# A change to a kernel

A Trainium2 kernel in raw Bass. Each change is traced through the code before it is run; then its result is given, and at the end why.

## The inputs

From the reference program:

~~~python
D_MODEL = 1024
BATCH = 1
SEQ = 512
DEPTH = 2
N_MIXERS = 2
N_A_LAYERS = (DEPTH + 1) // 2
N_B_LAYERS = DEPTH // 2
HG_EXPAND = 128
HG_HEADS = D_MODEL // HG_EXPAND
HG_KDIM = HG_EXPAND
HG_VDIM = D_MODEL // HG_HEADS
HG_CHUNK = 32
ATT_HEAD_DIM = 128
ATT_HEADS = D_MODEL // ATT_HEAD_DIM
DILATED_GROUPS = ((128, 1), (512, 4), (2048, 16))
N_GROUPS = len(DILATED_GROUPS)
ATT_QKV_COLS = N_GROUPS * 3 * ATT_HEADS * ATT_HEAD_DIM
ROPE_THETA = 500000.0
ROPE_DIM = ATT_HEAD_DIM // 4
D_FF = -(-(8 * D_MODEL) // (3 * 256)) * 256
NORM_EPS = 1e-6
ATT_HEADS_2 = 8
ATT_KV_HEADS = 2
ATT_HEAD_DIM_2 = 64
ATT_GROUP = ATT_HEADS_2 // ATT_KV_HEADS
WINDOW = 128
ATT_BLOCK = 128
ROPE_DIM_2 = ATT_HEAD_DIM_2 // 4
M_HEADS = 4
M_QK_DIM = 64
M_V_DIM = 128
M_CHUNK = 64
D_FF_2 = 4 * D_MODEL
EPS = 1e-6
ATT_Q_W = ATT_HEADS_2 * ATT_HEAD_DIM_2
ATT_KV_W = ATT_KV_HEADS * ATT_HEAD_DIM_2
M_QK_W = M_HEADS * M_QK_DIM
M_V_W = M_HEADS * M_V_DIM
D_IN = sum(IN_WIDTHS)
def setup_inputs(seed=0):
    out = dict(first_inputs(seed))
    for name, value in second_inputs(seed + 1).items():
        if name != "x":
            out[name + "_2"] = value
    return out
def setup_inputs(seed=0):
    import zlib
    import numpy as np
    out = dict(_drawn_inputs(seed))
    spreads = {}
    factors = {'norm_mix_2': 6.487,
     'att_q_norm_2': 8.0,
     'att_k_norm_2': 8.0,
     'att_sinks_2': 34.363,
     'm_head_norm_2': 8.0,
     'norm_ffn_2': 3.713}
    for name, (base, spread) in spreads.items():
        noise = np.random.default_rng([zlib.crc32(name.encode()), seed]).standard_normal(out[name].shape)
        drawn = base * np.exp(spread * noise) if base else spread * noise
        out[name] = jnp.asarray(drawn.astype(out[name].dtype))
    for name, factor in factors.items():
        out[name] = (out[name] * factor).astype(out[name].dtype)
    return out
~~~

## The kernel

This version passes the check below. Parts that the changes do not touch are left out, as marked.

~~~python
import concourse.bass as bass
import numpy as np
from concourse import mybir
from contextlib import ExitStack
F32 = mybir.dt.float32
F32R = mybir.dt.float32r
BF16 = mybir.dt.bfloat16
U16 = mybir.dt.uint16
I32 = mybir.dt.int32
ACT = mybir.ActivationFunctionType
ALU = mybir.AluOpType
AX = mybir.AxisListType.X
P = 128
# ... lines 14 to 16 left out
TB = S // P
# ... lines 18 to 26 left out
M_HEADS, M_CHUNK, M_DK = 4, 64, 64
# ... lines 28 to 33 left out
def constants():
# ... lines 35 to 48 left out
    q8 = np.zeros((P, 2))
    q8[:64, 0] = q8[64:, 1] = M_DK ** -0.5
    f["q8"] = q8
# ... lines 52 to 60 left out
    sel4 = np.zeros((P, M_HEADS, P))
    for h in range(M_HEADS):
# ... lines 63 to 69 left out
    tok = (4 * a_[None, :] + r_[:, None]).reshape(-1)
    qt, qa = tok[:, None], np.tile(a_, 4)[:, None]
# ... lines 72 to 88 left out
    at, where = 0, {}
# ... lines 90 to 93 left out
class Counts:
    def __init__(self, eng):
        self.eng, self.seen, self.given = eng, {}, {}
    def take(self, sem, n=1):
        self.seen[sem] = self.seen.get(sem, 0) + n
        self.eng.wait_ge(sem, self.seen[sem])
# ... lines 100 to 103 left out
    def give(self, ins, sem, n=1):
        ins.then_inc(sem, n)
        self.given[sem] = self.given.get(sem, 0) + n
    def made(self, sem, n):
        self.given[sem] = self.given.get(sem, 0) + n
    def own(self, sem):
        self.eng.wait_ge(sem, self.given[sem])
# ... lines 111 to 146 left out
def build(nc, a, out, where1, where2, where3, stop=None):
# ... lines 148 to 156 left out
    with ctx:
# ... lines 158 to 166 left out
        tmp = sb("tmp", [P, 8, S])
# ... lines 168 to 172 left out
        rstd, gbias = last_columns[:, 0:3 * TB].rearrange("p (a j) -> p a j", a=3), last_columns[0:M_HEADS, 12:16]
# ... lines 174 to 191 left out
        with ExitStack() as room:
            gate = sb("gate", [P, 16, S], F32, room)
            with ExitStack() as sub:
                z_km, z_vm = sb("z_km", [P, TB, 256], F32, sub), sb("z_vm", [P, TB, M_HEADS, P + 1], F32, sub)
                z_om, z_if = sb("z_om", [P, 4, S], F32, sub), sb("z_if", [M_HEADS, 2, S], F32, sub)
                srow = sb("srow", [M_HEADS, 8, 8], F32, sub)
# ... lines 198 to 201 left out
                with ExitStack() as sub2:
                    m_state = sb("m_state", [P, 7, P + 1], F32, sub2)
# ... lines 204 to 214 left out
        row = [cosT[0:M_HEADS, :], masks[0:M_HEADS, 2 * S:4 * S].bitcast(F32), sinT[0:M_HEADS, :],
               masks[0:M_HEADS, 0:2 * S].bitcast(F32)]
        decay_row, sdiag = sinT[64:64 + M_HEADS, :], srow[:, 0:M_HEADS, :]
        MAX_HI, MAX_LO, DECAY_HI, DECAY_LO = (slice(32 * i, 32 * i + M_HEADS) for i in range(4))
        mcol, sinks_neg = mod[:, 0:80], mod[:, 80:96]
        z_qm = yT[:, 6:8, :]
        G = ctx.enter_context(nc.psum_tensor("G", [P, 4, 512], F32))
        X = ctx.enter_context(nc.psum_tensor("X", [P, 4, 512], F32))
# ... lines 223 to 230 left out
        st = {k: sem("start_" + k) for k in ("columns", "columns_copied", "cond", "bounds", "std", "rstd", "x_transposed", "x_normed", "normed_transposed",
# ... lines 232 to 239 left out
        s_part, s_first, s_acc, s_mix = sem("half_tile_summed"), sem("first_square_ready"), sem("first_squares_added"), sem("mix_ready")
        s_h, s_n, s_uhi, s_u = sem("h_tile_ready"), sem("normed_tile_ready"), sem("u_hi_ready"), sem("u_ready")
        s_silu, s_ff, s_fhi, s_fr = sem("silu_ready"), sem("hidden_ready"), sem("hidden_hi_ready"), sem("hidden_split")
        d2p, d2a = sem("dve_made_for_pe"), sem("dve_made_for_act")
        a2d, a2p = sem("act_made_for_dve"), sem("act_made_for_pe")
        p2d, p2a = sem("pe_made_for_dve"), sem("pe_made_for_act")
        hs = {k: sem("hgrn_" + k) for k in ("logs", "sums", "decays", "ready", "scores", "masked", "k_end", "k_end_transposed", "k_end_copied", "updates",
# ... lines 247 to 253 stand in the diff
        at = {k: sem("attention_" + k) for k in ("rotated", "scores", "maximum", "weights", "transposed", "copied",
                                                 "output", "scaled", "output_transposed", "done")}
        s_rope1, s_back, s_res, s_out = sem("first_rope_done"), sem("result_transposed"), sem("result_ready"), sem("result_written")
        c1 = lambda k: con1[:, where1[k][0]:where1[k][1]]
        ident, ones, halves, freq, sign, q8 = (c1(k) for k in ("ident", "ones", "half", "freq", "sign", "q8"))
        mk = lambda k, lo, hi: masks[:, where3[k][0] + lo:where3[k][0] + hi].bitcast(BF16)
        identb = mk("identb", 0, P)
# ... lines 261 to 265 left out
        out_view = X[:, 2:4, :].rearrange("p b (i c) -> p (b i) c", c=256)
# ... lines 267 to 270 left out
        blk = lambda j: slice(j * P, (j + 1) * P)
        PASSES = ((0, 0), (0, 1), (1, 0))
        SUM_COLS = 96
        sums_of = lambda bank: bank[:, 0:TB * SUM_COLS].rearrange("p (j c) -> p j c", c=SUM_COLS)
        z_run = lambda *parts: [(sum(n for _, n in parts[:i]), first, n) for i, (first, n) in enumerate(parts)]
        Z_COLUMNS = (z_run((Z["q_a"], 512)), z_run((Z["k_a"], P), (Z["o_m"], P), (Z["q_m"], 256)), z_run((Z["k_m"], 512)),
                     z_run((Z["v_m"] + 256, 256), (Z["v_a"], P), (Z["if"], 2 * M_HEADS)), z_run((Z["o_m"] + P, 3 * P)))
# ... lines 278 to 305 left out
        def win_start(u):
            return 26 + 2 * u
        def win_at(T, after):
            return [u for u in range(WIN_UNITS) if win_start(u) + after == T]
        def head_start(h):
            return 62 + 4 * h
        def heads_at(T, after):
# ... lines 313 to 318 stand in the diff
        HG_LOGS, HG_SCANS, HG_EXPS, HG_READY = ((17, 18), (33, 35)), (19, 20, 36, 37), (20, 21, 37, 40), (21, 22, 41, 42)
        HG_ADA = {ADA_FIRST: (2, 4, 10), ADA_FIRST + 1: (7, 9, 14), ADA_FIRST + 2: (12, 13, 18), ADA_FIRST + 3: (16, 17, 21),
                  ADA_FIRST + 4: (28, 33, 38), ADA_FIRST + 5: (44, 45, 47), ADA_FIRST + 6: (49, 53, 55), ADA_FIRST + 7: (57, 61, 63)}
        FIRST_ADA, FIRST_SUMS = (0, 2, 1, 3), (G[:, 3, 0:256], G[:, 3, 256:512], X[:, 3, 0:256], X[:, 2, 0:256])
        ON_PE = {0: 2, 1: 2, 2: 2}
        FIRST_COLS = 64
        first_raw = [t.rearrange("p (s k n) -> p s k n", s=2, k=4) for t in (flat(hg_q[:, :, :]), flat(hg_f[:, :, :]), flat(hg_v[:, :, :]), flat(hg_g[:, :, :]))]
# ... lines 326 to 344 left out
        half = [slice(0, 256), slice(256, 512)]
# ... lines 346 to 426 left out
        def _(sp):
# ... lines 428 to 456 left out
            for name in order:
# ... lines 458 to 463 left out
                if name in ("z0", "z1"):
                    if name == "z0":
                        sp.wait_ge(s_rope1, 1)
                    else:
                        sp.wait_ge(ms["decay"], M_HEADS)
# ... lines 469 to 499 left out
        def _(act):
# ... lines 501 to 533 left out
            def norm_tail(name):
# ... lines 535 to 553 left out
                def deviation(hf, bank):
                    n.take(s_sqd)
                    j = slice(2 * hf, 2 * hf + 2)
                    n.give(sc.activation(rstd[:, 0, j], sums_of(X[:, bank, :])[:, j, 0], ACT.Sqrt, bias=EPS, scale=1.0 / D), s_std)
# ... lines 558 to 560 left out
                def sum_squares(hf, i):
# ... lines 562 to 565 left out
                    k = slice(4 + 2 * i, 6 + 2 * i)
# ... lines 567 to 576 left out
                def new_h_squares(hf, i):
# ... lines 578 to 581 left out
                    k = slice(4 + 2 * i, 6 + 2 * i)
# ... lines 583 to 623 left out
                else:
                    n.own(s_first)
                    sum_squares(0, 0)
                    y_scale(0, slice(0, 512))
                    y_scale(1, slice(0, 512))
                    sum_squares(0, 1)
                    y_scale(2, slice(0, 512))
                    deviation(0, 0)
                    y_scale(3, slice(0, 512))
                    n.own(s_sq0)
# ... lines 634 to 691 left out
            def normed(k):
# ... lines 693 to 783 left out
            def attention(T):
# ... lines 785 to 800 left out
                for t in att_at(T, 6):
                    if t % TB == TB - 1:
                        h = t // TB
                        act.wait_ge(at["output_transposed"], h + 1)
                        sc.copy(yT[:, h, :].rearrange("p (i a r) -> p i a r", i=TB, r=4), X[:, 3, :].rearrange("p (i r a) -> p i a r", i=TB, r=4)).then_inc(at["done"], 1)
                        n.made(at["done"], 1)
            def attention_tick(T):
# ... lines 808 to 825 left out
                for k in ks:
                    act.wait_ge(at["done"], k + 1)
# ... lines 828 to 916 left out
            def z_ticks(l):
                z_freed[0] = plan[f"z{l}"]["mine"] + 20
                for T in range(8, Z_TICKS):
# ... lines 920 to 924 left out
                    if T == BR_TICK - 3:
                        act.wait_ge(s_inner, plan[f"zg{l}"]["inner0"] + plan[f"zg{l}"]["blocks"])
                        act.wait_ge(ws["done"], n.given[ws["done"]])
# ... lines 928 to 1031 left out
        def _(dve):
            n = Counts(dve)
            v = nc.vector
            tt, ts, stt = v.tensor_tensor, v.tensor_scalar, v.scalar_tensor_tensor
            def link(ins):
                n.give(ins, s_dve)
                n.own(s_dve)
# ... lines 1039 to 1117 left out
            def boundary(name):
# ... lines 1119 to 1214 left out
                def normed(hf, k):
# ... lines 1216 to 1241 left out
                else:
# ... lines 1243 to 1267 left out
                    normed(0, 3)
                    lower(0, 2)
                    normed(0, 4)
                    lower(0, 3)
                    for k in range(5, KT):
                        normed(0, k)
# ... lines 1274 to 1284 left out
                if c0 is not None:
                    n.own(s_h)
# ... lines 1287 to 1289 left out
                for k in range(KT):
                    normed(1, k)
# ... lines 1292 to 1295 left out
            def mixing(l, q):
                m0, c0, g0 = 48 * l + 24 * q, 32 * l + 16 * q, 32 * l + 16 * q
                stt(mix[:, c0:c0 + 8], mod[:, m0 + 8:m0 + 16], 1.0, cols_b[:, g0:g0 + 8], ALU.add, ALU.mult)
                return stt(mix[:, c0 + 8:c0 + 16], mod[:, m0 + 16:m0 + 24], 1.0, cols_b[:, g0 + 8:g0 + 16], ALU.add, ALU.mult)
# ... lines 1300 to 1309 left out
            n.take(st["std"])
# ... lines 1311 to 1349 left out
            n.give(ts(lbc[:, 1, :], lbc[:, 0, :], -1.0, 1.0, ALU.mult, ALU.add), st["bounds_ready"])
            n.take(s_in, 16 * 6)
            def hgrn(T):
# ... lines 1353 to 1362 left out
                    n.give(v.tensor_tensor_scan(hg_f[:, h, :], tmp[:, 6, :], hg_f[:, h, :], 0.0, ALU.mult, ALU.add), hs["sums"])
                for h in hg_pair(HG_READY, T):
# ... lines 1365 to 1369 left out
                    n.give(stt(hg_f[:, h, :], yT[:, 4 + h % 4, :], lbc[:, 1, h:h + 1], Di, ALU.mult, ALU.mult), hs["ready"])
# ... lines 1371 to 1373 left out
                for h in hg_at(T, 1):
                    n.take(hs["updates"])
                    link(v.tensor_copy(hg_state[:, 1, :], X[:, 0, 0:P]))
                    for c in range(1, 15):
                        ins = stt(hg_state[:, c + 1, :], hg_state[:, c, :], decay[:, h, c:c + 1], X[:, c % 4, blk(c // 4)], ALU.mult, ALU.add)
                        if c < 14:
                            link(ins)
                    n.give(ins, hs["states"])
                for h in hg_at(T, 4):
                    n.take(hs["std"])
# ... lines 1384 to 1386 left out
                    n.give(tt(by4(tmp[:, 5, :]), by4(X[:, 0, :]), rstd[:, 1, :].unsqueeze(2).broadcast_to([P, TB, P]), ALU.mult), hs["normed"])
                for h in hg_at(T, -1):
                    if h:
                        n.take(hs["k_end_transposed"])
                    n.own(hs["ready"])
# ... lines 1392 to 1396 left out
            def hg_gated(h):
                n.take(hs["scaled"])
                dve.wait_ge(s_free["act"], hg_landed("g", h))
                n.give(tt(hg_g[:, h, :], hg_q[:, h, :], hg_g[:, h, :], ALU.mult), hs["done"])
# ... lines 1401 to 1403 left out
            def hg_ticks():
                for T in range(HG_TICKS):
# ... lines 1406 to 1409 left out
                    elif T == 62:
                        n.own(hs["done"])
# ... lines 1412 to 1421 left out
                n.own(hs["done"])
# ... lines 1423 to 1425 left out
                n.own(hs["done"])
                hg_lower(7)
            def rope_tables():
# ... lines 1429 to 1435 left out
                link(ts(tmp[:, 0, :], tmp[:, 0, :], freq, None, ALU.mult))
                link(ts(tmp[:, 1, :], tmp[:, 0, :], float(1 / two_pi), magic, ALU.mult, ALU.add))
                link(ts(tmp[:, 1, :], tmp[:, 1, :], -magic, None, ALU.add))
                for c in (c_a, c_b, c_c):
                    link(stt(tmp[:, 0, :], tmp[:, 1, :], -c, tmp[:, 0, :], ALU.mult, ALU.add))
                n.give(ts(tmp[:, 2, :], tmp[:, 0, :], 3.1415925, -3.1415925, ALU.min, ALU.max), d2a)
                n.take(a2d)
                link(ts(sinT[:, :], sinT[:, :], sign, None, ALU.mult))
# ... lines 1444 to 1450 left out
            def attention(T):
                for t in att_at(T, 0):
# ... lines 1453 to 1456 left out
                    ts(stat[:, c + 1:c + 2], stat[:, c:c + 1], -ATT_SCALE, None, ALU.mult).then_inc(at["maximum"], 1)
                for t in att_at(T, 4):
                    c = 4 * (t % 2)
                    dve.wait_ge(at["output"], t + 1)
                    link(v.reciprocal(stat[:, c + 3:c + 4], stat[:, c + 2:c + 3]))
                    ts(att_o[t % 2], X[:, t % 2, 0:P], stat[:, c + 3:c + 4], None, ALU.mult).then_inc(at["scaled"], 1)
            def rotation(p, b, j, part):
# ... lines 1464 to 1467 left out
                if part == 0:
                    dve.wait_ge(s_free["act"], plan[f"at_qk{p}"]["mine"] + 4 * b + 2 * j + 2)
                    if n.given.get(at["rotated"]):
                        n.own(at["rotated"])
# ... lines 1472 to 1492 left out
            def window_keys(T, l):
                swap = [i + 8 if i < 8 else i - 8 if i < 16 else i for i in range(32)]
                if T == 8 and l == 0:
                    n.give(ts(sinks_neg, sinks[:, :], -1.0, None, ALU.mult), s_dve)
# ... lines 1497 to 1504 left out
                elif T == 20:
                    n.take(s_con2, 32)
                    n.own(s_dve)
                    link(stt(z_k[:, 0, :], z_k[:, 0, :], cols_b[:, KN + l:KN + l + 1], tmp[:, 4, :], ALU.mult, ALU.mult))
                    n.give(rope(z_k[:, 0:1, :], tmp[:, 4:5, :], swap, P, 1), ws["k_rotated"])
                elif T == 21:
                    for t in range(4):
                        ins = stt(z_q[:, t, :], z_q[:, t, :], cols_b[:, QN + l:QN + l + 1], tmp[:, t, :], ALU.mult, ALU.mult)
                    n.give(ins, ws["q_scaled"])
                elif T in (22, 24):
                    i = T - 22
                    n.own(ws["q_scaled"])
                    if i == 0:
                        n.own(ws["k_rotated"])
                    n.give(rope(z_q[:, i:i + 2, :], tmp[:, 4 + i:6 + i, :], swap, P, 2), ws["q_rotated"])
            def window(T, l):
# ... lines 1521 to 1526 left out
                for u in win_at(T, 0):
# ... lines 1528 to 1530 left out
                    link(stt(stat[:, c + 2:c + 4], stat[:, c:c + 2], -(SW_DIM ** -0.5), sinks_neg[:, h:h + 2], ALU.mult, ALU.min))
                    n.give(tt(stat[:, c + 6:c + 8], stat[:, c + 2:c + 4], sinks[:, h:h + 2], ALU.add), ws["maximum"])
            def m_gates(T):
# ... lines 1534 to 1536 left out
                wide = lambda t: t.unsqueeze(2).broadcast_to([M_HEADS, 8, M_CHUNK])
                g = srow[:, 0, :]
                if T == 42:
                    n.take(ms["softplus"])
                    link(ts(R[1], gf, 0.0, None, ALU.min))
# ... lines 1542 to 1562 left out
                elif T == 48:
                    link(v.tensor_tensor_scan(gf, R[3], R[2], 0.0, ALU.add, ALU.max))
                    ts(R[2], gf, -1.0, None, ALU.mult)
# ... lines 1566 to 1571 left out
                elif T == 54:
                    n.take(ms["rows_upper"])
                    tt(sdiag[:, :, :], srow[:, 6:7, :].broadcast_to([M_HEADS, M_HEADS, 8]),
                       sel4[0:M_HEADS, :].rearrange("p (h c) -> p h c", h=M_HEADS)[:, :, 0:8], ALU.mult)
                    tt(rows_r[MAX_LO, :], R[2], rows_r[MAX_HI, :].bitcast(F32), ALU.subtract)
                    n.give(tt(rows_r[DECAY_LO, :], decay_row, rows_r[DECAY_HI, :].bitcast(F32), ALU.subtract), ms["rows_split"])
                elif T == 60:
                    n.take(ms["columns"])
                    for i in range(3):
                        v.tensor_copy(mcol[:, 16 * i:16 * i + 16].rearrange("p (j h) -> p j h", j=TB),
# ... lines 1582 to 1592 stand in the diff
                    n.own(ms["columns_copied"])
                    q_alone(0)
                for h in heads_at(T, 0):
                    k_end(h)
                for h in heads_at(T, 1):
                    W = tmp[:, (0, 5)[h % 2], :]
                    n.take(ms["weights_exp"])
                    n.take(ms["scores"])
                    n.give(tt(W, W, X[:, 1, :], ALU.mult), ms["weights"])
# ... lines 1602 to 1618 stand in the diff
                for h in heads_at(T, 5):
                    n.take(ms["squares"])
                    den = out_view[:, :, P:P + 1].rearrange("p j o -> p (j o)")
                    link(ts(stat[:, 0:4], den, -1.0, None, ALU.mult))
                    link(tt(stat[:, 4:8], den, stat[:, 0:4], ALU.max))
                    link(tt(stat[:, 4:8], stat[:, 4:8], mcol[:, 32 + h:48:4], ALU.max))
                    link(stt(stat[:, 8:12], stat[:, 4:8], EPS, stat[:, 4:8], ALU.mult, ALU.mult))
                    n.give(stt(stat[:, 12:16], stat[:, 12:16], 1.0 / P, stat[:, 8:12], ALU.mult, ALU.add), ms["variance"])
                    n.take(ms["std"])
                    link(v.reciprocal(stat[:, 20:24], stat[:, 16:20]))
                    n.give(tt(yT[:, 4 + h, :].rearrange("p (j c) -> p j c", j=TB), out_view[:, :, 0:P],
                              stat[:, 20:24].unsqueeze(2).broadcast_to([P, TB, P]), ALU.mult), ms["normed"])
                for h in heads_at(T, 7):
# ... lines 1632 to 1634 left out
                    n.give(stt(yT[:, 4 + h, :], X[:, 3, :], cols_a[:, MHN + 4 * l + h:MHN + 4 * l + h + 1], z_om[:, h, :],
                               ALU.mult, ALU.mult), ms["done"])
# ... lines 1637 to 1658 left out
            def m_split(T):
                for k in M_SPLIT.get(T, ()):
                    n.own(ms["done"])
# ... lines 1662 to 1676 left out
            for name in order:
                if name == "hg":
                    hg_ticks()
                elif name in TAILS:
# ... lines 1681 to 1687 left out
                    n.own(s_mix)
# ... lines 1689 to 1717 left out
                elif name.startswith("z"):
                    v.memset(z_ift[:, :, :], 0.0)
                    n.give(v.memset(z_vm[:, :, :, P:P + 1], 1.0), d2a)
# ... lines 1721 to 1754 left out
        def _(pe):
            n = Counts(pe)
            mm, tr = nc.tensor.matmul, nc.tensor.transpose
# ... lines 1758 to 1778 left out
            def plain(name, b, x_hi, x_lo, tiles, x0, chunks, ms=range(4), tick=None):
                g = plan[name]
                for s in chunks:
# ... lines 1782 to 1785 left out
                    for m in ms:
# ... lines 1787 to 1803 left out
                        if joined and s == 0:
                            for f in range(4):
                                nc.tensor.matmul(G[:, m, blk(f)], hT[:, 4 + f, blk(m)], ident, start=f == 0, stop=False, is_transpose=True, skip_group_check=True)
                        for part in (spec if isinstance(spec, list) else [None]):
                            for k in range(nk):
# ... lines 1809 to 1812 left out
                                for iw, ix in PASSES:
                                    first = kk == 0 and (iw, ix) == (0, 0) and (part is None or part is spec[0]) and not joined
                                    last = kk == last_k and (iw, ix) == (1, 0)
                                    if part is None:
                                        c0, c1_ = spec or (m * P, m * P + P)
                                        ins = mm(G[0:c1_ - c0, m, :], w[iw][:, k, c0:c1_], xs[ix][:, x0(b) + kk, :],
                                                 start=first, stop=last, skip_group_check=True)
                                    else:
                                        tok, (c0, c1_), (o0, o1) = part
                                        ins = mm(G[:, m, o0:o1], tokens(xs[ix][:, kk, :], tok), w[iw][:, k, c0:c1_],
                                                 start=first, stop=last, skip_group_check=True)
# ... lines 1824 to 1827 left out
            def last_k_apart(name, b, x_hi, x_lo, x0, tick):
# ... lines 1829 to 1832 left out
                def step(m, k):
                    if m == 0:
                        pe.wait_ge(split_done, base + x0(b) + k + 1)
                    for iw, ix in PASSES:
                        ins = mm(G[:, m, :], w[iw][:, k, blk(m)], xs[ix][:, x0(b) + k, :], start=(k, iw, ix) == (0, 0, 0), stop=(k, iw, ix) == (3, 1, 0),
                                 skip_group_check=True)
# ... lines 1839 to 1846 left out
            def tokens(t, tok):
                return t[:, blk(tok)] if isinstance(tok, int) else t[:, tok]
            def half_step(name, hf, s, m, k, b, x_hi, x_lo):
                g, slot, kk = plan[name], slot_of(name, b, s), 4 * s + k
                w, xs = (w_hi[slot], w_lo[slot]), (x_hi, x_lo)
                for iw, ix in PASSES:
                    ins = mm(half_tile(hf, m), w[iw][:, k, m * P:m * P + P], xs[ix][:, kk, half[hf]],
                             start=m % 2 == 0 and kk == 0 and (iw, ix) == (0, 0), stop=kk == g["ktiles"] - 1 and (iw, ix) == (1, 0),
                             skip_group_check=True)
                return ins
            def tail(name, x_hi, x_lo):
# ... lines 1858 to 1860 left out
                bank = 2 if kind == "s" else 0
# ... lines 1862 to 1870 left out
                for hf in range(2):
                    for s in (s0, s0 + 1):
                        if hf == 0:
                            pe.wait_ge(s_lo, g["c0"] + g["chunks"] + s + 1)
                        for m in range(4):
# ... lines 1876 to 1899 left out
                            if at == (0, 1, 1):
                                n.take(s_acc)
                                column_sums(bank, tmp[:, 0, :], range(TB), True)
# ... lines 1903 to 1912 left out
            def column_sums(bank, sq, js, start):
                for j in js:
                    ins = mm(X[:, bank, SUM_COLS * j:SUM_COLS * j + SUM_COLS], sq[:, blk(j)], ones[:, 0:SUM_COLS], start=start and j == 0, stop=True,
                             skip_group_check=True)
# ... lines 1917 to 1947 left out
            def head(name, x_hi, x_lo, tiles):
# ... lines 1949 to 1953 left out
                for hf in range(2):
# ... lines 1955 to 1957 left out
                    for s in range(2):
# ... lines 1959 to 1968 left out
                        for k, ms in steps:
                            kk = 4 * s + k
                            pe.wait_ge(s_u, base + 8 * hf + kk + 1)
                            for m in ms:
                                if by_token:
                                    for iw, ix in PASSES:
                                        ins = mm(G[:, m, :], xs[ix][:, kk, blk(m)], w[iw][:, k, :], start=kk == 0 and (iw, ix) == (0, 0),
                                                 stop=kk == 7 and (iw, ix) == (1, 0), skip_group_check=True)
# ... lines 1977 to 1982 left out
                            done = ms[-1] == tiles_of[-1]
                            if hf and kk == 3 and done:
# ... lines 1985 to 1992 left out
                            elif kind == "d":
# ... lines 1994 to 1998 left out
                                elif kk == 5 and done:
                                    second_h_sums()
                                elif kk == 6 and not done:
# ... lines 2002 to 2004 left out
                            elif kk == 5 and done:
                                second_h_sums()
                            elif kk == 6 and not done:
# ... lines 2008 to 2010 left out
            def ada_sum(i):
# ... lines 2012 to 2014 left out
                for q in range(4):
                    ins = mm(X[:, 3, SUM_COLS * q:SUM_COLS * q + SUM_COLS], accs[:, i % 2, blk(q)], ones[:, 0:SUM_COLS], start=True, stop=True,
                             skip_group_check=True)
# ... lines 2018 to 2026 left out
            def first_direct(p):
                pe.wait_ge(s_ada_first[p][0], 16)
                for q in range(4):
                    for k in range(ON_PE[p]):
                        mm(FIRST_SUMS[p][:, FIRST_COLS * q:FIRST_COLS * q + FIRST_COLS], first_raw[p][:, 0, k, blk(q)],
                           cond[:, k:k + 1].broadcast_to([P, FIRST_COLS]), start=q == k == 0 and p != 1, stop=False, skip_group_check=True)
            def first_sum(p):
                pe.wait_ge(s_astep, 8 * p + 8)
                for q in range(4):
                    ins = mm(FIRST_SUMS[p][:, FIRST_COLS * q:FIRST_COLS * q + FIRST_COLS], first_acc(p)[:, blk(q)], ones[:, 0:FIRST_COLS],
                             start=p not in ON_PE and q == 0, stop=True, skip_group_check=True)
                ins.then_inc(s_asum, 1)
            def first_block(x_hi, x_lo):
                def step(s, m, k):
                    w, xs = (w_hi[s], w_lo[s]), (x_hi, x_lo)
                    for iw, ix in PASSES:
                        ins = mm(G[:, m, :], w[iw][:, k, blk(m)], xs[ix][:, 4 * s + k, :], start=(s, k, iw, ix) == (0, 0, 0, 0),
                                 stop=(s, k, iw, ix) == (1, 3, 1, 0), skip_group_check=True)
# ... lines 2045 to 2099 left out
            def hgrn(T):
# ... lines 2101 to 2103 left out
                for h in hg_at(T, 0):
                    n.take(hs["ready"])
                    for j in range(TB):
                        ins = mm(X[:, 2, blk(j)], hg_f[:, h, blk(j)], hg_q[:, h, blk(j)], start=True, stop=True, skip_group_check=True)
# ... lines 2108 to 2111 left out
                for h in hg_at(T, 1):
                    n.take(hs["k_end_copied"])
                    n.take(hs["masked"])
                    if h:
                        pe.wait_ge(hs["normed"], h)
# ... lines 2117 to 2121 left out
                    for c in range(15):
                        r = slice(32 * (c % 4), 32 * (c % 4) + 32)
                        ins = mm(X[:, c % 4, blk(c // 4)], tmp[r, 1, blk(c // 4)], hg_v[r, c // 4, blk(h)],
                                 start=True, stop=True, skip_group_check=True)
                    n.give(ins, hs["updates"])
                for h in hg_at(T, 3):
                    n.take(hs["states"])
                    for j in range(TB):
                        mm(X[:, 0, blk(j)], tmp[:, 2 + h % 2, blk(j)], hg_v[:, j, blk(h)], start=j == 0, stop=False, skip_group_check=True)
                    for c in range(1, 16):
                        r = slice(32 * (c % 4), 32 * (c % 4) + 32)
                        ins = mm(X[r, 0, blk(c // 4)], hg_q[:, h, 32 * c:32 * c + 32], hg_state[:, c, :],
                                 start=False, stop=c == 15, skip_group_check=True, tile_position=(0, 32 * (c % 4)))
                    n.give(ins, hs["output"])
                for h in [h for h in range(HG_HEADS) if hg_back(h) == T]:
                    n.take(hs["normed"])
# ... lines 2138 to 2140 left out
            def attention(T):
                for t in att_at(T, 5):
                    h, i = divmod(t, TB)
                    pe.wait_ge(at["scaled"], t + 1)
                    if i == 0 and h:
                        pe.wait_ge(at["done"], h)
# ... lines 2147 to 2149 left out
                for t in att_at(T, 0):
# ... lines 2151 to 2159 left out
                    mm(Sx[:, 0:hi - lo], identb, mk("dil", lo, hi), start=True, stop=False, skip_group_check=True)
                    for g in range(GROUPS):
                        c0, c1_ = (w0 + w1 * (g - 1), w0 + w1 * g) if g else (0, w0)
                        for r in range(4):
                            keys = k(g)[:, r:P * i + P:4] if g else k(0)[:, P * i + P - w0:P * i + P]
                            ins = mm(Sx[32 * r:32 * r + 32, c0:c1_], q(g)[:, P * i + r:P * i + P:4], keys,
                                     start=False, stop=True, skip_group_check=True, tile_position=(0, 32 * r))
                    ins.then_inc(at["scores"], 1)
                for t in att_at(T, 3):
# ... lines 2169 to 2171 left out
                    cols = lambda g: slice(g * D + h * P, g * D + (h + 1) * P)
                    pe.wait_ge(at["copied"], t + 1)
                    for g in (1, 2):
                        for r in range(4):
                            mm(X[32 * r:32 * r + 32, t % 2, 0:P], pt[0:w1, P * (nb + g - 1) + 32 * r:P * (nb + g - 1) + 32 * r + 32],
                               at_v[0:w1, r, cols(g)], start=g == 1, stop=False, skip_group_check=True, tile_position=(0, 32 * r))
                    for j in range(nb):
                        ins = mm(o, pt[:, blk(j)], at_v[:, i - nb + 1 + j, cols(0)], start=False, stop=j == nb - 1, skip_group_check=True)
                    ins.then_inc(at["output"], 1)
# ... lines 2181 to 2201 left out
            def out_piece(i):
# ... lines 2203 to 2211 left out
                for k in (k0, k0 + 1):
# ... lines 2213 to 2215 left out
                    for iw, ix in PASSES:
                        ins = mm(G[:, m, :], w[iw][:, k, blk(m)], xs[ix][:, kk, :], start=(kk, iw, ix) == (0, 0, 0), stop=False, skip_group_check=True)
                if i == 7:
                    ins.then_inc(s_inner, 1)
            def out_last():
# ... lines 2221 to 2223 left out
                for k in (2, 3):
                    pe.wait_ge(split_done, base + 4 + k + 1)
                    for m in range(4):
                        for iw, ix in PASSES:
                            ins = mm(G[:, m, :], w[iw][:, k, blk(m)], xs[ix][:, 4 + k, :], start=False, stop=(k, iw, ix) == (3, 1, 0), skip_group_check=True)
                        if k == 3:
                            ins.then_inc(s_tile, 1)
            def window_keys(T):
                if T in (11, 12):
                    if T == 11:
                        n.take(ws["q_squares"])
                    for t in range(2 * (T - 11), 2 * (T - 11) + 2):
                        ins = mm(X[:, t, :], halves, tmp[:, t, :], start=True, stop=True)
                    n.give(ins, ws["q_sums"])
                elif T == 15:
                    n.take(ws["k_squares"])
                    n.take(ws["q_std"], 2)
                    n.give(mm(X[:, 0, :], halves, tmp[:, 4, :], start=True, stop=True), ws["k_sums"])
            def window(T):
                for u in win_at(T, 0):
# ... lines 2244 to 2250 left out
                    for a_ in range(2):
                        mm(X[:, a_, 0:256], identb, mk("sw", 256 if i else 0, 512 if i else 256), start=True, stop=False, skip_group_check=True)
                    for a_ in range(2):
                        r = slice(64 * a_, 64 * a_ + 64)
                        ins = mm(X[:, a_, 0 if i else P:256], z_q[r, t, blk(i)], tmp[r, kv, lo:(i + 1) * P],
                                 start=False, stop=True, skip_group_check=True)
                    n.give(ins, ws["scores"])
                for u in win_at(T, 6):
                    t, i = divmod(u, 4)
                    kv, keys = t // 2, keys_of(i)
                    if i == 0 and u:
                        n.take(ws["done"])
                    for j, kb in enumerate(keys):
                        for a_ in range(2):
                            ins = mm(X[64 * a_:64 * a_ + 64, 3, blk(i)], z_v[:, kb, 64 * kv:64 * kv + 64], win_pt[u % 2][:, blk(a_ * len(keys) + j)],
                                     start=i == 0, stop=kb == i, skip_group_check=True, tile_position=(0, 64 * a_))
                    if i == 3:
                        n.give(ins, ws["output"])
# ... lines 2269 to 2276 left out
            def gate_columns(T):
# ... lines 2278 to 2282 left out
                for j in range(TB):
                    mm(X[:, 0, 68 * j:68 * j + 68], cosT[:, blk(j)], ident[:, 32:100], start=j == 0, stop=True, skip_group_check=True)
                ins = mm(X[:, 0, 272:304], ones[0:M_HEADS, 0:P], sdiag[:, :, :], start=False, stop=True, skip_group_check=True)
                n.give(ins, ms["columns"])
            def mlstm(T):
                for pr in range(2):
                    if T == 60 + pr:
                        if pr:
                            n.take(ws["copied"])
                        transposes(X[:, 1 + pr, :], lambda j: z_km[:, j, pr * P:(pr + 1) * P], TB, ms["k_transposed"])
# ... lines 2293 to 2312 stand in the diff
                    if h == 0:
# ... lines 2314 to 2322 stand in the diff
                for h in heads_at(T, 2):
                    if h == 0:
                        n.take(ms["k_copied"])
                    n.take(ms["k_end"])
# ... lines 2327 to 2336 stand in the diff
                window(T)
                gate_columns(T)
                mlstm(T)
            operand = {}
            def u_ready():
                operand[name] = (s_u, n.at(s_u))
                n.skip(s_u, KT * (2 if name in HEADS else 1))
# ... lines 2344 to 2347 left out
            def value_tiles(b, m):
                return [(m if b < 2 else slice(m, S, 4), (0, 512), (0, 512))]
            def z_tiles(b, m):
                if b == 2:
                    return [(m, (0, 512), (0, 512))]
                if b == 3:
                    return [(m, (0, 3 * P + 2 * M_HEADS), (0, 3 * P + 2 * M_HEADS))]
                return gate_rows if (b, m) == (4, 3) else None
            def gate_rows():
                for j in range(TB):
                    ins = tr(G[0:GATE_AT + M_HEADS, 3, blk(j)], z_ift[:, j, 0:GATE_AT + M_HEADS], ident)
# ... lines 2359 to 2370 left out
            for name in order:
# ... lines 2372 to 2403 left out
                elif name.startswith("br"):
                    u_ready()
                    linear(name, u_hi, u_lo, x0=lambda b: 0 if b < 2 else 4, tick=lambda t: z_steps(BR_TICK + t) if t <= 8 else None)
                    n.take(ms["done"])
# ... lines 2408 to 2446 left out
~~~

## The check

Each version is built for the chip and then run in the instruction-level simulator with its race detector on. The run must end, and the outputs must be finite and agree with the reference within bounds. A version can fail by a data race, a semaphore race, a deadlock, NaN or inf, wrong values, a read of memory that it has not written, or a refusal by the build. The simulator fills memory that was never written with NaN and refuses most reads of bytes that still belong to an earlier tile.

## Change 1, to the kernel above

~~~diff
--- before.py
+++ after.py
@@ -247,7 +247,7 @@
                                             "states", "output", "squares", "std", "normed", "transposed", "scaled", "done")}
         ms = {k: sem("mlstm_" + k) for k in ("softplus", "rows", "rows_exp", "rows_upper", "rows_split", "rows_selected", "columns", "columns_copied", "k_transposed", "k_copied", "exponents", "weights_exp",
                                              "q_alone", "k_end", "scores", "decay", "weights", "q_decayed", "updates", "states",
-                                             "output", "squares", "variance", "std", "normed", "transposed", "done")}
+                                             "intra", "output", "squares", "variance", "std", "normed", "transposed", "done")}
         ws = {k: sem("window_" + k) for k in ("q_squares", "k_squares", "q_sums", "k_sums", "q_std", "k_std", "q_scaled", "q_rotated", "k_rotated", "k_ready",
                                               "scores", "maximum", "weights", "normalized", "transposed", "copied", "output", "done", "sinks")}
         s_gate = sem("gates_ready")
@@ -313,6 +313,8 @@
             return [h for h in range(M_HEADS) if head_start(h) + after == T]
         def keys_of(i):
             return (i - 1, i) if i else (0,)
+        def m_half(i):
+            return slice(64 * (i % 2), 64 * (i % 2) + 64)
         def m_bank(c):
             return (2, c // 2) if c % 2 else (c // 6, c // 2 % 3)
         HG, HG_TICKS = (("q", 0), ("f", 0), ("v", 0), ("f", 1), ("q", 1), ("v", 1), ("g", 0), ("g", 1)), 64
@@ -1582,11 +1584,11 @@
                                       X[:, 0, 0:272].rearrange("p (j c) -> p j c", j=TB)[:, :, 32 * i:32 * i + M_HEADS])
                     n.give(v.tensor_copy(mcol[:, 48:80], X[:, 0, 272:304]), ms["columns_copied"])
             def q_alone(h):
-                n.give(ts(tmp[:, 1, :], z_qm[:, h // 2, :], q8[:, h % 2:h % 2 + 1], None, ALU.mult), ms["q_alone"])
+                own = m_half(h)
+                n.give(ts(tmp[own, 1, :], z_qm[own, h // 2, :], M_DK ** -0.5, None, ALU.mult), ms["q_alone"])
             def k_end(h):
-                pr = h // 2
                 for j in range(TB):
-                    ins = ts(tmp[:, 3, blk(j)], z_km[:, j, pr * P:(pr + 1) * P], mcol[:, 16 + 4 * j + h:17 + 4 * j + h], None, ALU.mult)
+                    ins = ts(tmp[:, 3, 64 * j:64 * j + 64], z_km[:, j, 64 * h:64 * h + 64], mcol[:, 16 + 4 * j + h:17 + 4 * j + h], None, ALU.mult)
                 n.give(ins, ms["k_end"])
             def mlstm(T, l):
                 if T == 61:
@@ -1602,17 +1604,18 @@
                     qs = tmp[:, (2, 7)[h % 2], :]
                     n.take(ms["decay"])
                     n.own(ms["q_alone"])
-                    n.give(tt(qs, tmp[:, 1, :], X[:, 0, :], ALU.mult), ms["q_decayed"])
+                    n.give(tt(qs[m_half(h), :], tmp[m_half(h), 1, :], X[m_half(h), 0, :], ALU.mult), ms["q_decayed"])
                     if h + 1 < M_HEADS:
                         n.own(ms["q_decayed"])
                         q_alone(h + 1)
                 for h in heads_at(T, 3):
                     n.take(ms["updates"])
-                    link(v.tensor_copy(m_state[:, 0, :], X[:, 0, 0:P + 1]))
+                    own = m_half(h)
+                    link(v.tensor_copy(m_state[own, 0, :], X[own, 0, 0:P + 1]))
                     for c in range(1, 7):
                         bank, i = m_bank(c)
-                        ins = stt(m_state[:, c, :], m_state[:, c - 1, :], mcol[:, 48 + 8 * h + c:49 + 8 * h + c],
-                                  X[:, bank, (P + 1) * i:(P + 1) * (i + 1)], ALU.mult, ALU.add)
+                        ins = stt(m_state[own, c, :], m_state[own, c - 1, :], mcol[own, 48 + 8 * h + c:49 + 8 * h + c],
+                                  X[own, bank, (P + 1) * i:(P + 1) * (i + 1)], ALU.mult, ALU.add)
                         if c < 6:
                             link(ins)
                     n.give(ins, ms["states"])
@@ -2293,20 +2296,10 @@
                 for h in heads_at(T, 6):
                     n.take(ms["normed"])
                     transposes(X[:, 3, :], lambda j: yT[:, 4 + h, blk(j)], TB, ms["transposed"])
-                for h in heads_at(T, 4):
-                    n.take(ms["states"])
-                    n.take(ms["done"] if h else ws["done"])
-                    W, qs = tmp[:, (0, 5)[h % 2], :], tmp[:, (2, 7)[h % 2], :]
-                    for j in range(TB):
-                        mm(out_view[:, j, 0:P + 1], W[:, blk(j)], z_vm[:, j, h, :], start=j % 2 == 0, stop=False, skip_group_check=True)
-                    for c in range(1, 8):
-                        r = slice(64 * (c % 2), 64 * (c % 2) + 64)
-                        ins = mm(out_view[r, c // 2, 0:P + 1], qs[:, 64 * c:64 * c + 64], m_state[:, c - 1, :],
-                                 start=False, stop=c == 7, skip_group_check=True)
-                    n.give(ins, ms["output"])
                 for h in heads_at(T, 0):
-                    pr = h // 2
-                    if h == 0:
+                    if h:
+                        n.take(ms["states"])
+                    else:
                         n.take(ms["columns_copied"])
                         n.take(ms["k_copied"])
                     mm(X[:, 0, :], identb, mk("ml", 0, 512), start=True, stop=False)
@@ -2314,9 +2307,31 @@
                         n.take(ms["rows_selected"])
                     n.give(mm(X[:, 0, :], sel_max[:, blk(h)], rows_r[:, :], start=False, stop=True), ms["exponents"])
                     n.take(ms["q_alone"])
-                    for j in range(TB):
-                        ins = mm(X[:, 1, blk(j)], tmp[:, (4, 6)[pr], blk(j)], tmp[:, 1, blk(j)], start=True, stop=True, skip_group_check=True)
+                    own = m_half(h)
+                    for c in range(8):
+                        tok = slice(64 * c, 64 * c + 64)
+                        ins = mm(X[m_half(c), 1, tok], tmp[own, (4, 6)[h // 2], tok], tmp[own, 1, tok], start=True, stop=True,
+                                 skip_group_check=True, tile_position=(64 * (h % 2), 64 * (c % 2)))
                     n.give(ins, ms["scores"])
+                for h in heads_at(T, 4):
+                    if h == M_HEADS - 1:
+                        n.take(ms["states"])
+                    n.take(ms["done"] if h else ws["done"])
+                    own, W, qs = m_half(h), tmp[:, (0, 5)[h % 2], :], tmp[:, (2, 7)[h % 2], :]
+                    across, along = [c for c in range(8) if (c + h) % 2], [c for c in range(8) if (c + h) % 2 == 0]
+                    for c in across + along:
+                        r = m_half(c)
+                        ins = mm(out_view[r, c // 2, 0:P + 1], W[r, 64 * c:64 * c + 64], z_vm[r, c // 2, h, :], start=c % 4 < 2, stop=c == 0,
+                                 skip_group_check=True, tile_position=(64 * (c % 2), 64 * (c % 2)))
+                        if c == across[-1]:
+                            n.give(ins, ms["intra"])
+                    for c in along + across:
+                        if c == across[0]:
+                            n.own(ms["intra"])
+                        if c:
+                            ins = mm(out_view[m_half(c), c // 2, 0:P + 1], qs[own, 64 * c:64 * c + 64], m_state[own, c - 1, :],
+                                     start=False, stop=True, skip_group_check=True, tile_position=(64 * (h % 2), 64 * (c % 2)))
+                    n.give(ins, ms["output"])
                 for h in heads_at(T, 1):
                     n.take(ms["weights_exp"])
                     n.give(mm(X[:, 0, :], sel_decay[:, blk(h)], rows_r[:, :], start=True, stop=True), ms["decay"])
@@ -2327,10 +2342,10 @@
                     n.take(ms["weights"])
                     n.take(ms["q_decayed"])
                     for c in range(7):
-                        r = slice(64 * (c % 2), 64 * (c % 2) + 64)
+                        r = m_half(c)
                         bank, i = m_bank(c)
-                        ins = mm(X[:, bank, (P + 1) * i:(P + 1) * (i + 1)], tmp[r, 3, blk(c // 2)], z_vm[r, c // 2, h, :],
-                                 start=True, stop=True, skip_group_check=True)
+                        ins = mm(X[m_half(h), bank, (P + 1) * i:(P + 1) * (i + 1)], tmp[r, 3, 64 * (c // 2):64 * (c // 2) + 64], z_vm[r, c // 2, h, :],
+                                 start=True, stop=True, skip_group_check=True, tile_position=(64 * (c % 2), 64 * (h % 2)))
                     n.give(ins, ms["updates"])
             def z_steps(T):
                 window_keys(T)
~~~

### Trace

1. The diff, hunk by hunk.
- `ms` gains the semaphore "intra".
- `m_half(i)` is new: partitions 0-63 or 64-127.
- `q_alone` writes only `tmp[own, 1, :]`, with an immediate scale. `k_end` packs 4 x 64 columns of `tmp[:, 3]`.
- `q_decayed` and the state recurrence run on `own` rows only.
- On PE the `heads_at(T, 4)` block moves behind `heads_at(T, 0)`, and the take of "states" is split between them. Scores become eight 64x64 products in X bank 1. The output becomes eight intra and seven inter products in banks 2 and 3.
- Updates write 64 rows, with `tile_position`.

2. `q_alone` for h=1: `own` is 64:128, reading `z_qm[64:128, 0, :]`. The old mask `q8[64:, 1] = M_DK ** -0.5` kept the same rows at the same scale. Readers of `tmp[:, 1]` are the scores (`tmp[own, 1, tok]`) and `tmp[m_half(h), 1, :]`. Does any reader touch the unwritten half? Neither does, and `qs` is read as `qs[own, ...]`.

3. `k_end`, h=3, j=3: writes columns 192:256 from `z_km[:, 3, 192:256]`. `z_km` is `[P, TB, 256]`, four heads of 64, so this is in range. Updates at c=6 read `tmp[0:64, 3, 192:256]`: chunk 6 is token tile 3, lower half, which matches. The output has M=64 rows at `m_half(3)` = 64:128, and position (0, 64) agrees with the operand starts.

4. Row tiles in the updates: odd c uses row tile 64 and even c uses 0. `m_bank` sends odd c to bank 2, c=0,2,4 to bank 0 and c=6 to bank 1. The Trainium skill's PSUM page says two TensorE writes from different row tiles of one tiling mode into one bank × quadrant collide; here each bank sees one row tile. Closed.

5. Recurrence, h=1: `m_state[64:128, 0..6]` is computed from `X[64:128, ...]`, the rows the updates wrote, with scalars `mcol[own, 48 + 8h + c]`. Those come from a matmul whose lhsT is `ones[0:M_HEADS, 0:P]`, so all 128 partitions hold them. Tensor, scalar and output start at the same partition, and each dependent step is a `link`. The copied slice reads c=0 in bank 0, columns 0:129, matching `m_bank(0)` = (0, 0).

6. Scores, h=0, c=1: lhsT `tmp[0:64, 4, 64:128]`, rhs `tmp[0:64, 1, 64:128]`, output `X[64:128, 1, 64:128]`, position (0, 64). Keys land on partitions and queries on columns, as W expects. h=3 uses row tile 64 and `tmp[:, 6]`. Within a head the row tile is constant, so bank 1 sees only one row tile.

The halves `X[other, 1, tok]` are no longer written, yet `tt(W, W, X[:, 1, :], ...)` reads the whole bank. Were those bytes ever written? At T=60 `transposes(X[:, 1 + pr, :]...)` with pr=0 fills bank 1 over four blocks, so they are. The off-chunk products go nowhere: the new output reads only `W[r, 64 * c:64 * c + 64]` with r = `m_half(c)`. Stale values are harmless.

7. Counts for "states". DVE gives 4. PE takes at `heads_at(T, 0)` for h=1,2,3 and once more at `heads_at(T, 4)` for h=3: four in all. At T=66 PE takes state 1 (head 0), issues head 1's exponents and scores, then head 0's output. State 1 is already taken there, so `m_state[0:64]` is complete. "done" is taken for h=1,2,3 and once at "br": four. "ws done": u=4, 8, 12, then head 0: four.

8. Does the move let head 1's exponents overwrite live PSUM? They go to bank 0 and the scores to bank 1. DVE's recurrence reads banks 0, 1 and 2, and "states" ends it first. Head 0's output uses banks 2 and 3 only.

Does ACT, released earlier, overwrite W in use? Head h+1 writes the other of `(0, 5)`, last read by output h-1, which PE issued before exponents h+1; the tensor page says matmuls complete in program order. `tmp[:, 3]` is rewritten by `k_end(h+1)` after DVE took "updates" of h. No cycle appears either: head 1's scores need `q_alone(1)`, given at T=63, before states at T=65.

9. Output, h=0: across = [1,3,5,7], along = [0,2,4,6]. `out_view[:, c // 2]` lies in bank 2 + c//4. Starts are at c = 1, 5, 0, 4. Each clears its own 64 partitions' quadrants of its own bank, before c = 3, 7, 2, 6 overwrite there on clear bits. The c=1 start (64-127) leaves 0-63 alone. Inter products follow with `start=False` and add; each c has 129 columns inside a 256 slot. c=0 has no inter product and carries `stop=c == 0`.

For h=1: across = [0,2,4,6], along = [1,3,5,7]. The starts are 0, 4, 1, 5, again ahead of 2, 6, 3, 7. In the second loop `n.own` runs at c=0 and the inter product is skipped, so c=2 comes after the wait.

10. Row tile collisions in the output, h=0. Across intra uses row tile 64 on quadrants 2-3; across inter uses row tile 0 on those same quadrants. The increment sits on the last across intra, and PE waits `n.own(ms["intra"])` (value h+1 in the first layer) before the first across inter, so these are ordered. Along intra and along inter share row tile 0.

Across intra (64, 64) and along intra (0, 0) can overlap in bank 2 on different quadrants. Is that a collision? The PSUM page quotes a vendor guide against different row tiles in one bank, but its measured error is for one bank × quadrant, and its rule guards by bank × quadrant. Here the quadrants are disjoint. Some doubt remains.

11. Bank 2 and 3 handover: head h's updates into bank 2 follow `n.take(ms["normed"])` of h-1 in the earlier `heads_at(T, 6)` block. Output h follows "states" (bank 2) and "done" of h-1 (bank 3). At h=0, "ws done" frees bank 3. Closed by those waits.

12. Legality: DVE operands start at 0 or 64, each with one SBUF tensor plus PSUM or scalars. Tile positions match operand and output starts throughout. One more semaphore is small growth; the full total is in left-out lines.

13. Weighing: arithmetic, counts and buffer reuse all close. The riskiest new access is the pair of row tiles meeting in banks 2 and 3; `n.own(ms["intra"])` orders the same-quadrant case, and the rest are in disjoint quadrants. A bank conflict would be the likeliest failure. The forecast is a pass.

Verdict before the run: it passes the check (chance of passing: 82 in 100).

### Result

The version passed the check.

## Why change 1 passed

A near version failed with a data race:

~~~text
PsumBankConflict: PSUM bank conflict (core 0): PE WRITE(X) and the earlier PE WRITE(X) both use PSUM bank 6, partitions 64-95, and nothing orders them: the earlier instruction is PE instruction #9392 and engine PE is only synchronized with PE instructions through #9354. PSUM collision: two Tensor Engine matmuls from different row tiles (stationary operands at SBUF partitions 64 and 0, tiling mode 64x64) write the same PSUM bank quadrant (partitions 64-127 and 64-127) without ordering. The PE array runs different row tiles of one tiling mode concurrently; on trn2 this is NRT error 1004 (PSUM_COLLISION) at 4 or more fp32 columns per matmul and silently wrong sums at 1-2 columns.
[cut]
~~~

From that version to this one:

~~~diff
--- before.py
+++ after.py
@@ -248,5 +248,5 @@
         ms = {k: sem("mlstm_" + k) for k in ("softplus", "rows", "rows_exp", "rows_upper", "rows_split", "rows_selected", "columns", "columns_copied", "k_transposed", "k_copied", "exponents", "weights_exp",
                                              "q_alone", "k_end", "scores", "decay", "weights", "q_decayed", "updates", "states",
-                                             "output", "squares", "variance", "std", "normed", "transposed", "done")}
+                                             "intra", "output", "squares", "variance", "std", "normed", "transposed", "done")}
         ws = {k: sem("window_" + k) for k in ("q_squares", "k_squares", "q_sums", "k_sums", "q_std", "k_std", "q_scaled", "q_rotated", "k_rotated", "k_ready",
                                               "scores", "maximum", "weights", "normalized", "transposed", "copied", "output", "done", "sinks")}
@@ -2319,11 +2319,17 @@
                     n.take(ms["done"] if h else ws["done"])
                     own, W, qs = m_half(h), tmp[:, (0, 5)[h % 2], :], tmp[:, (2, 7)[h % 2], :]
-                    for c in range(8):
+                    across, along = [c for c in range(8) if (c + h) % 2], [c for c in range(8) if (c + h) % 2 == 0]
+                    for c in across + along:
                         r = m_half(c)
-                        mm(out_view[r, c // 2, 0:P + 1], W[r, 64 * c:64 * c + 64], z_vm[r, c // 2, h, :], start=c % 4 < 2, stop=False,
-                           skip_group_check=True, tile_position=(64 * (c % 2), 64 * (c % 2)))
-                    for c in range(1, 8):
-                        ins = mm(out_view[m_half(c), c // 2, 0:P + 1], qs[own, 64 * c:64 * c + 64], m_state[own, c - 1, :],
-                                 start=False, stop=c == 7, skip_group_check=True, tile_position=(64 * (h % 2), 64 * (c % 2)))
+                        ins = mm(out_view[r, c // 2, 0:P + 1], W[r, 64 * c:64 * c + 64], z_vm[r, c // 2, h, :], start=c % 4 < 2, stop=c == 0,
+                                 skip_group_check=True, tile_position=(64 * (c % 2), 64 * (c % 2)))
+                        if c == across[-1]:
+                            n.give(ins, ms["intra"])
+                    for c in along + across:
+                        if c == across[0]:
+                            n.own(ms["intra"])
+                        if c:
+                            ins = mm(out_view[m_half(c), c // 2, 0:P + 1], qs[own, 64 * c:64 * c + 64], m_state[own, c - 1, :],
+                                     start=False, stop=True, skip_group_check=True, tile_position=(64 * (h % 2), 64 * (c % 2)))
                     n.give(ins, ms["output"])
                 for h in heads_at(T, 1):
~~~

The easiest break is on PE, where intra and inter products of one chunk write the same PSUM rows. For h=0, intra chunk 1 has `tile_position=(64, 64)`; its inter product has `(64 * (h % 2), 64 * (c % 2))` = (0, 64). Both write `out_view[64:128, 0, 0:P + 1]`, in X bank 2.

The near version issued all intra products and then inter `for c in range(1, 8)`, with no wait between. Its message fits: G takes four banks, so bank 6 is X bank 2; both writes cover partitions 64-127, with stationary operands at 64 and 0. The pair is likely intra and inter of chunk 1 or 3 for an even head. The message does not print the loops.

The rule is in the message and the Trainium skill's PSUM page: writes from different row tiles of one tiling mode to one bank × quadrant need ordering. Queue order does not give it.

This version increments `ms["intra"]` on the last across product, and `n.own(ms["intra"])` precedes the first across inter product. The tensor page says matmuls complete in program order, so that increment covers the earlier across intra products. Along products share one row tile, so they need no wait. All intra products still come before all inter products, as in the near version, so each `start` stays ahead of the accumulation.

The trace in hindsight. The forecast was right. Step 10 decided it: it found the exact pair, row tile 64 then 0 on the same two quadrants, and closed it with `n.own(ms["intra"])`. One claim is too wide: step 6's "bank 1 sees only one row tile" holds for the scores alone. Step 4 itself puts the c=6 update in bank 1 from row tile 0, so for an odd head it follows scores from row tile 64 on partitions 64-127 of that bank; `n.take(ms["weights"])` ahead of the updates orders the two. Step 10's open doubt, different row tiles in one bank on disjoint quadrants, is settled for the checker, which accepted it; the vendor guide quoted on the PSUM page words the ban by bank, and no chip run is given (not run). Step 6 rested on the left-out body of `transposes`, step 7's count on the left-out `WIN_UNITS`, and step 8 on left-out ACT lines. The pass bears these out only as far as the simulator goes.

To carry over. When matmuls are cut into row tiles, list for each PSUM bank × quadrant the row tile and tiling mode of every writer, and where two of one tiling mode differ in row tile look for a wait or an explicit drain between them, since queue order on PE is not enough.
